# A change to a kernel

A Trainium2 kernel in raw Bass for eight cores. Each change is traced through the code before it is run; then its result is given, and at the end why.

## The inputs

From the reference program:

~~~python
D_MODEL = 1024
BATCH = 1
SEQ = 512
DEPTH = 1
CHUNK = 64
Q_BLOCK = 128
DSA_WIDTH = D_MODEL // 2
DSA_HEAD_DIM = 64
DSA_HEADS = DSA_WIDTH // DSA_HEAD_DIM
IDX_HEADS = 8
IDX_DIM = 64
TOPK_MAX = 256
HG_WIDTH = D_MODEL - DSA_WIDTH
HG_DK = 128
HG_HEADS = HG_WIDTH // HG_DK
HG_DV = HG_WIDTH // HG_HEADS
D_FF = ((8 * D_MODEL // 3 + 255) // 256) * 256
ALPHA = (2.0 * DEPTH) ** 0.25
BETA = (8.0 * DEPTH) ** -0.25
LN_EPS = 1e-5
RMS_EPS = 1e-6
SPLIT_SIZES = (DSA_WIDTH, DSA_WIDTH, DSA_WIDTH, IDX_HEADS * IDX_DIM, IDX_DIM, IDX_HEADS,
               HG_HEADS * HG_DK, HG_HEADS * HG_DK, HG_WIDTH, HG_WIDTH)
D_PROJ = sum(SPLIT_SIZES)
kernel_name = "hybrid_dsa_hgrn2_deepnorm_block"
_drawn_inputs = setup_inputs
def setup_inputs(seed: int = 0) -> dict:
    key = jax.random.key(seed)
    keys = jax.random.split(key, 16)
    f32 = jnp.float32
    x = jax.random.normal(keys[0], (BATCH, SEQ, D_MODEL), f32)
    col_scale = []
    for j, s in enumerate(SPLIT_SIZES):
        col_scale.append(jnp.full((s,), BETA if j in (2, 8) else 1.0, f32))
    col_scale = jnp.concatenate(col_scale)
    w_in = jax.random.normal(keys[1], (DEPTH, D_MODEL, D_PROJ), f32) * (D_MODEL ** -0.5) * col_scale
    w_out = jax.random.normal(keys[2], (DEPTH, D_MODEL, D_MODEL), f32) * (D_MODEL ** -0.5) * BETA
    hg_lb_logits = 0.1 * jax.random.normal(keys[3], (DEPTH + 1, HG_HEADS * HG_DK), f32)
    hg_norm_g = 1.0 + 0.02 * jax.random.normal(keys[4], (DEPTH, HG_WIDTH), f32)
    ln1_g = 1.0 + 0.02 * jax.random.normal(keys[5], (DEPTH, D_MODEL), f32)
    ln1_b = 0.02 * jax.random.normal(keys[6], (DEPTH, D_MODEL), f32)
    w_gate = jax.random.normal(keys[7], (DEPTH, D_MODEL, D_FF), f32) * (D_MODEL ** -0.5) * BETA
    w_up = jax.random.normal(keys[8], (DEPTH, D_MODEL, D_FF), f32) * (D_MODEL ** -0.5) * BETA
    w_down = jax.random.normal(keys[9], (DEPTH, D_FF, D_MODEL), f32) * (D_FF ** -0.5) * BETA
    ln2_g = 1.0 + 0.02 * jax.random.normal(keys[10], (DEPTH, D_MODEL), f32)
    ln2_b = 0.02 * jax.random.normal(keys[11], (DEPTH, D_MODEL), f32)
    return {"x": x, "w_in": w_in, "w_out": w_out, "hg_lb_logits": hg_lb_logits,
            "hg_norm_g": hg_norm_g, "ln1_g": ln1_g, "ln1_b": ln1_b, "w_gate": w_gate,
            "w_up": w_up, "w_down": w_down, "ln2_g": ln2_g, "ln2_b": ln2_b}
def setup_inputs(seed=0):
    import zlib
    import numpy as np
    out = dict(_drawn_inputs(seed))
    spreads = {}
    factors = {'hg_lb_logits': 3.249,
     'hg_norm_g': 8.0,
     'ln1_g': 2.694,
     'ln1_b': 2.732,
     'ln2_g': 2.921,
     'ln2_b': 2.83}
    for name, (base, spread) in spreads.items():
        noise = np.random.default_rng([zlib.crc32(name.encode()), seed]).standard_normal(out[name].shape)
        drawn = base * np.exp(spread * noise) if base else spread * noise
        out[name] = __import__('jax').numpy.asarray(drawn.astype(out[name].dtype))
    for name, factor in factors.items():
        out[name] = (out[name] * factor).astype(out[name].dtype)
    return out
~~~

## The kernel

This version passes the check below. Parts that the changes do not touch are left out, as marked.

~~~python
from contextlib import ExitStack
import concourse.bass as bass
from concourse import mybir
F32 = mybir.dt.float32
F32R = mybir.dt.float32r
I32 = mybir.dt.int32
ALU = mybir.AluOpType
ACT = mybir.ActivationFunctionType
CORES = 8
P = 128
SEQ, D = 512, 1024
OWN = SEQ // CORES
PRIOR = SEQ - OWN
TILES = SEQ // P
KT = D // P
HEADS, DH = 8, 64
PAIRS = HEADS // 2
TOPK = 128
HG = 4
CH = 64
PRIOR_CHUNKS = PRIOR // CH
# ... lines 22 to 25 left out
IDX_SCALE = (64 ** -0.5) * (8 ** -0.5)
# ... lines 27 to 29 left out
LEVELS = [32, 16, 8, 4, 2, 1]
NL = len(LEVELS)
# ... lines 32 to 34 left out
OWN_COLUMNS = ((1536, 2120), (0, 3656))
OUT_TILES = [4, 5, 6, 7, 0, 1, 2, 3]
# ... lines 37 to 44 stand in the diff
         + [("value", 3144, 0), ("value", 3144, 1)]
         + [("in", "dv", 1280, 256)]
         + [("out", i) for i in range(KT // 2)]
         + [("ffn", c, i) for c in range(len(CHUNKS)) for i in range(KT // ffn_tiles(c))]
# ... lines 49 to 54 stand in the diff
OUT0 = SLABS.index(("out", 0))
DOWN0 = SLABS.index(("down", 0))
# ... lines 57 to 63 stand in the diff
    if SLABS[m][:3] == ("in", "dk", 768):
        FREED.append((RING, DECAYED))
    if SLABS[m][:3] == ("in", "dv", 1024):
# ... lines 67 to 69 left out
    if SLABS[m][:3] == ("in", "dv", 1280):
        FREED += [(RING + 4 + i, m) for i in range(4)]
PLACES = RING + 8
# ... lines 73 to 82 stand in the diff
X1T_BANK = (7, 4, 2, 3)
AT_BANK = [2 * (h // 4) + h % 2 for h in range(HEADS)]
# ... lines 85 to 113 left out
def array_of(n):
    def name(m):
        kind = SLABS[m][0]
        return "ik" if SLABS[m][1] == "ik" else "in" if kind in ("own", "value") else kind
    return name(n), sum(1 for m in range(n) if name(m) == name(n))
def build(nc, xT, x_own, absent, columns, ln1_g, ln1_b, ln2_g, ln2_b, slabs, out):
    with ExitStack() as ctx:
        def sem(name):
            return ctx.enter_context(nc.semaphore(name))
        top = [16512]
        def at(name, shape, dt, offset):
            return nc.alloc_sbuf_tensor_at(name, shape, dt, offset=offset)
# ... lines 126 to 134 left out
        ident = keep("ident", [P, P])
        level_mask = keep("level_mask", [P, NL, CH // 2], I32)
        dist = keep("dist", [P, SEQ])
        gone = keep("gone", [P, SEQ])
# ... lines 139 to 146 left out
        iw2 = keep("iw2", [P, PAIRS])
# ... lines 148 to 151 left out
        chunk_sum = keep("chunk_sum", [P, HG, PRIOR_CHUNKS])
# ... lines 153 to 159 left out
        xT_hi = keep("xT_hi", [P, KT, SEQ], F32R)
        xT_lo = keep("xT_lo", [P, KT, SEQ], F32R)
        raw_at = top[0]
        ring = keep("ring", [P, RING, 2048])
# ... lines 164 to 169 stand in the diff
        kkT = keep("kkT", [P, HG, SEQ])
        G_at = top[0]
        GT = keep("GT", [P, HG, SEQ])
        yT_at = top[0]
# ... lines 174 to 181 left out
        ik2_at = top[0]
        ik2 = keep("ik2", [P, SEQ])
        score_at = top[0]
        score = keep("score", [P, SEQ])
        hq_at = top[0]
        hqT = keep("hqT", [P, HG, OWN])
        kk_own = keep("kk_own", [P, HG, OWN])
        G_own = keep("G_own", [P, HG, OWN])
        qgT = keep("qgT", [P, HG, OWN])
# ... lines 191 to 197 stand in the diff
        x_raw = at("x_raw", [P, KT, SEQ], F32, kk_at)
        keep_state = at("keep_state", [P, SEQ], F32, bm_at)
# ... lines 200 to 205 stand in the diff
        ik_hi = at("ik_hi", [P, SEQ], F32R, bm_at + 4096)
        iq_parts = at("iq_parts", [P, PAIRS, 2, OWN], F32R, bm_at + 6144)
        iq_hi = at("iq_hi", [P, PAIRS, OWN], F32R, score_at)
        own_n = at("own_n", [P, 512], F32, bm_at + 2048)
        x1 = at("x1", [P, 512], F32, hq_at + 2048)
# ... lines 211 to 220 left out
        ps = ctx.enter_context(nc.psum_tensor("ps", [P, 8, 512], F32))
        x_loaded = [sem(f"x_loaded{i}") for i in range(len(FIRST))]
        slab_loaded = [sem(f"slab_loaded{s}") for s in range(PLACES)]
        first_loaded = [sem(f"first_loaded{i}") for i in range(len(FIRST))]
# ... lines 225 to 230 stand in the diff
        unit_done, unit_out = sem("unit_done"), sem("unit_out")
        own_copied, own_ps, own_out = sem("own_copied"), sem("own_ps"), sem("own_out")
        iw_ready, ik_ready = sem("iw_ready"), sem("ik_ready")
        ik_hi_done, ik_lo_done, iq_step = sem("ik_hi_done"), sem("ik_lo_done"), sem("iq_step")
        idx_done, rel_done, acc_done, acc_shifted = (sem(s) for s in ("idx_done", "rel_done", "acc_done", "acc_shifted"))
        topk_step, mask_ready, mask_spread, bias_ready = (
            sem(s) for s in ("topk_step", "mask_ready", "mask_spread", "bias_ready"))
        lb_step, lb_exp = sem("lb_step"), sem("lb_exp")
        f_done, kk_done, ln_done, G_done = sem("f_done"), sem("kk_done"), sem("ln_done"), sem("G_done")
        suffix, own_kept, R_done, R_exp, kd_mul = (sem(s) for s in ("suffix", "own_kept", "R_done", "R_exp", "kd_mul"))
        prior_ps, prior_out = sem("prior_ps"), sem("prior_out")
        lev_sub, lev_exp, lev_mul, lev_ps, A_step = (
            sem(s) for s in ("lev_sub", "lev_exp", "lev_mul", "lev_ps", "A_step"))
        qg_exp, qg_mul = sem("qg_exp"), sem("qg_mul")
        A_hi_done, A_lo_done = sem("A_hi_done"), sem("A_lo_done")
# ... lines 246 to 253 left out
        stats_done, stats_spread = sem("stats_done"), sem("stats_spread")
        x1T_ps, x1T_act, x1T_dve, x1_step = sem("x1T_ps"), sem("x1T_act"), sem("x1T_dve"), sem("x1_step")
        silu_done, h_done, h_ps, hT_out = (sem(s) for s in ("silu_done", "h_done", "h_ps", "hT_out"))
        last_step, stored = sem("last_step"), sem("stored")
        block = ctx.enter_context(nc.Block())
        def raw(n):
            s = slot_of(n)
            return ring[:, s, :] if s < RING else more[s - RING][:]
# ... lines 262 to 276 stand in the diff
        @block.sync
        def _(sp):
            def load(n):
                before = FREED[n][1]
                if before == DECAYED:
                    sp.wait_ge(kd_mul, 1)
                elif before == LOGITS:
                    sp.wait_ge(qk_done, 2)
                elif before == TURNED:
                    sp.wait_ge(pT_done, PAIRS)
                elif before is not None:
                    wait_used(sp, before)
# ... lines 289 to 300 stand in the diff
            sp.dma_start(gone[0:OWN, :], absent.partition_broadcast(OWN).rearrange("p a s -> p (a s)")
# ... lines 302 to 312 stand in the diff
                                 v[:, 512 * half:512 * (half + 1)].partition_broadcast(OWN).rearrange("p a d -> p (a d)")
                                 ).then_inc(par_loaded, 16)
            for n in range(parameters[0], NS):
                load(n)
            sp.wait_ge(last_step, 2)
            sp.dma_start(out[:, 0:256], x1[:, 0:256]).then_inc(stored, 16)
            sp.wait_ge(stored, 32)
        @block.tensor
        def _(pe):
            mm, turn = nc.tensor.matmul, nc.tensor.transpose
            def three(o, a_hi, a_lo, b_hi, b_lo, first, end):
                mm(o, a_hi, b_hi, start=first, stop=False)
                mm(o, a_hi, b_lo, start=False, stop=False)
                return mm(o, a_lo, b_hi, start=False, stop=end)
            def keep_warm(count):
                for _ in range(count):
# ... lines 329 to 343 stand in the diff
                if kind == "y":
                    pe.wait_ge(A_lo_done, 1)
                    for part in range(2):
                        for i in range(TILES):
                            c = slice(i * 512 + (2 * u + part) * P, i * 512 + (2 * u + part + 1) * P)
                            last = three(ps[:, j % 2, 256 * part:256 * part + 256], hi[:, c], lo[:, c],
# ... lines 350 to 358 stand in the diff
                        for kt in range(KT):
                            c = slice(kt * 256, kt * 256 + 256)
                            last = three(ps[:, j % 2, 256 * part:256 * part + 256], xT_hi[:, kt, i * P:(i + 1) * P],
                                         xT_lo[:, kt, i * P:(i + 1) * P], hi[:, c], lo[:, c], kt == 0, kt == KT - 1)
                else:
                    for kt in tiles:
                        c = slice((2 * kt + u) * P, (2 * kt + u + 1) * P)
                        last = three(ps[:, j % 2, :], hi[:, c], lo[:, c], xT_hi[:, kt, :], xT_lo[:, kt, :],
                                     kt == 0, kt == KT - 1)
                if KT - 1 in tiles:
# ... lines 369 to 389 stand in the diff
                    for half in range(2):
                        last = mm(ps[OWN * half:OWN * (half + 1), o_bank, 0:cols], stationary,
                                  raw(n)[:, (2 * kk + half) * cols:(2 * kk + half + 1) * cols],
                                  start=first and kk == 0, stop=end and kk == len(rows) - 1)
                last.then_inc(slab_used, 1)
            def own_products(p, parts=range(KT // 2)):
# ... lines 396 to 401 stand in the diff
            def own_turned(p):
                pe.wait_ge(own_copied, p + 1)
                if p:
                    pe.wait_ge(own_out, HQ + 1)
                for g in range(4):
                    last = turn(ps[:, 3, g * P:(g + 1) * P], own_n[:, g * P:(g + 1) * P], ident[:])
                last.then_inc(own_ps, 1)
            def four_heads(keys, h0, done):
                for h in range(h0, h0 + 4):
                    a, b = DH * (h % 2), OWN * AT_HALF[h]
                    last = mm(ps[b:b + OWN, 4 + AT_BANK[h], :], own_q[a:a + DH, h // 2, :], keys(a, h // 2),
# ... lines 413 to 433 left out
            def levels():
# ... lines 435 to 439 left out
                for l, m in enumerate(LEVELS):
                    bank, c = (6, 256 + 128 * l) if l < 2 else (7, 128 * (l - 2))
                    for h in range(HG):
                        X = E[:, l, h, :]
# ... lines 444 to 480 left out
            def weighted_values(g):
                pe.wait_ge(pT_out, 2 * (g // 2) + 2)
                bank = 4 if g < 2 else 7
                pe.wait_ge(masked, 1 if g < 2 else PAIRS)
                pe.wait_ge(unit_out, OF_KIND["dv"][1 if g < 2 else 3] + 1)
                for j in range(TILES):
                    for h in (2 * g, 2 * g + 1):
                        b, q = OWN * (h % 2), OWN * AT_HALF[h]
                        last = mm(ps[b:b + OWN, bank, (g % 2) * OWN:(g % 2 + 1) * OWN], vN[:, j, h * DH:(h + 1) * DH],
                                  pT[:, AT_BANK[h], j, q:q + OWN], start=(j == 0), stop=(j == TILES - 1))
                last.then_inc(pv_done, 1)
            def mix(i):
# ... lines 493 to 496 left out
                    pe.wait_ge(aT_out, i - 1)
                beside(MIX_BANK, OUT0 + i, 512, [(hgT if i < 2 else aT)[:, kt % 4, :] for kt in OUT_TILES[2 * i:2 * i + 2]],
# ... lines 499 to 516 stand in the diff
            unit(dk[3])
            unit(dv[0])
# ... lines 519 to 555 left out
            def turn_hidden(c):
# ... lines 557 to 559 left out
                for b in range(CHUNKS[c][1] // P):
                    last = turn(ps[:, 4 + c % 2, OWN * b:OWN * (b + 1)], h_n[OWN:P, c % 2, b * P:(b + 1) * P],
# ... lines 562 to 573 left out
        def _(act):
            def cp(o, i, scale=1.0):
                return nc.scalar.activation(o, i, ACT.Copy, scale=scale)
# ... lines 577 to 609 stand in the diff
                    c = 256 * (g // 2)
                    if g == 0:
                        act.wait_ge(mask_ready, 1)
                    cp(vN[:, 2 * u:2 * u + 2, c:c + 256], src.rearrange("p (i f) -> p i f", i=2)).then_inc(unit_out, 1)
                else:
                    cp(yT[:, 2 * g:2 * g + 2, :], src.rearrange("p (i f) -> p i f", i=2)).then_inc(unit_out, 1)
            def own_copy(p):
                wait_used(act, OWN_SLABS[(p + 1) * KT // 2 - 1])
# ... lines 618 to 622 left out
            def to_heads(p, scale):
# ... lines 624 to 626 left out
                cp(own_q[:], turned_of(p), scale).then_inc(own_out, 1)
            def exps(g):
                act.wait_ge(masked, g + 1)
                nc.scalar.activation(probs[:, g, :], probs[:, g, :], ACT.Exp, bias=nmax[:, g:g + 1], scale=-1.0,
                                     accum_out=rsum[:, g:g + 1]).then_inc(exp_done, 1)
# ... lines 632 to 653 stand in the diff
                    act.wait_ge(acc_done, g - 1)
# ... lines 655 to 667 stand in the diff
            nc.scalar.activation(qgT[:], G_own[:], ACT.Exp).then_inc(qg_exp, 1)
            own_copy(1)
            act.wait_ge(lev_sub, 2 * NL)
            nc.scalar.activation(E[:], E[:], ACT.Exp).then_inc(lev_exp, 1)
            out_of(dk[2])
# ... lines 673 to 682 stand in the diff
            cp(AT[0:OWN, 3, :, :].rearrange("p h t -> p (h t)"), ps[0:OWN, 5, 256:512]).then_inc(prior_out, 1)
            act.wait_ge(prior_out, 1)
# ... lines 685 to 698 stand in the diff
            turned_p(1)
            wait_used(act, VALUE0 + 1)
            for g in range(2):
                last = nc.scalar.activation(o_sq[:, g, :], ps[:, 6, g * P:(g + 1) * P], ACT.Square,
                                            accum_out=o_rms[:, g:g + 1])
            last.then_inc(sq_done, 1)
# ... lines 705 to 754 left out
            act.dma_start(out[:, 256:512], x1[:, 256:512]).then_inc(stored, 16)
        @block.vector
        def _(dve):
# ... lines 758 to 766 stand in the diff
                                ).then_inc(lo_done, 1)
            V.memset(eps_ln[:], LN_EPS)
            V.memset(eps_rms[:], RMS_EPS)
# ... lines 770 to 784 stand in the diff
            V.tensor_tensor(lb_e[:], lb_l, lb_m[:].unsqueeze(1).broadcast_to([P, 2, HG]), ALU.subtract).then_inc(lb_step, 1)
            dve.wait_ge(lb_exp, 1)
            V.tensor_tensor(lb_m[:], lb_e[:, 0, :], lb_e[:, 1, :], ALU.add).then_inc(lb_step, 1)
            dve.wait_ge(lb_step, 3)
            V.reciprocal(lb_m[:], lb_m[:]).then_inc(lb_step, 1)
            dve.wait_ge(lb_step, 4)
# ... lines 791 to 803 stand in the diff
            dve.wait_ge(iq_step, 1)
            for odd in range(2):
                rows = slice(OWN * odd, OWN * (odd + 1))
# ... lines 807 to 813 stand in the diff
                if g == 0:
                    ins = V.tensor_scalar(acc[:], rel[:, 0, :], iw2[:, 0:1], None, ALU.mult)
                else:
                    dve.wait_ge(acc_done, g)
                    ins = V.scalar_tensor_tensor(out=acc[:], in0=rel[:, g % 2, :], scalar=iw2[:, g:g + 1], in1=acc[:],
                                                 op0=ALU.mult, op1=ALU.add)
                ins.then_inc(acc_done, 1)
            dve.wait_ge(acc_shifted, 1)
            dve.wait_ge(consts_ready, 1)
            V.tensor_tensor(score[0:OWN, :], acc[0:OWN, :], half_sum[0:OWN, :], ALU.add).then_inc(topk_step, 1)
            dve.wait_ge(topk_step, 1)
            dve.wait_ge(gone_loaded, 16)
            V.scalar_tensor_tensor(out=score[0:OWN, :], in0=gone[0:OWN, :], scalar=NEG, in1=score[0:OWN, :],
# ... lines 827 to 832 stand in the diff
                    dve.wait_ge(topk_step, t + 2)
                    if t % 2 == 0:
                        V.max(out=top8[0:OWN, :], in_=score[0:OWN, :]).then_inc(topk_step, 1)
                    else:
# ... lines 837 to 889 stand in the diff
                V.tensor_tensor_reduce(out=probs[:, g, :], in0=ps[:, 4 + g, :], in1=probs[:, g, :], scale=-1.0,
                                       scalar=3.0e38, op0=ALU.add, op1=ALU.min, accum_out=nmax[:, g:g + 1]
                                       ).then_inc(masked, 1)
            for g in range(PAIRS):
                dve.wait_ge(exp_done, g + 1)
# ... lines 895 to 901 stand in the diff
                                ).then_inc(o_normed, 1)
            dve.wait_ge(o_turned, 1)
            dve.wait_ge(hg_scaled, HG)
            V.tensor_tensor(hgT[:].rearrange("p h t -> p (h t)"), ps[:, 6, 256:512],
                            hgT[:].rearrange("p h t -> p (h t)"), ALU.mult).then_inc(r_step, 1)
            def residual(s):
                wait_used(dve, (OUT0 + KT // 2, NS)[s] - 1)
# ... lines 909 to 953 left out
        def _(pool):
# ... lines 955 to 974 left out
            g.tensor_tensor(xo[:], xT_hi[:, :, PRIOR:SEQ].bitcast(F32), xT_lo[:, :, PRIOR:SEQ].bitcast(F32), ALU.add
                            ).then_inc(xo_ready, 1)
            then(g.iota(dist[:], pattern=[[-1, SEQ]], base=PRIOR, channel_multiplier=1,
                        allow_small_or_imprecise_dtypes=True))
            then(g.tensor_scalar(dist[OWN:P, :], dist[OWN:P, :], -float(OWN), None, ALU.add))
            then(g.tensor_scalar(score[:], dist[:], 0.0, None, ALU.max))
            then(g.tensor_scalar(dist[:], dist[:], -1.0, 0.0, ALU.mult, ALU.max))
# ... lines 982 to 988 stand in the diff
                g.tensor_scalar(kkT[:, h, :], GT[:, h, :], -1.0, 1.0, ALU.mult, ALU.add).then_inc(kk_done, 1)
            G4 = GT[:].rearrange("p h (c t) -> p h c t", t=CH)
            pool.wait_ge(suffix, PRIOR_CHUNKS)
            pool.wait_ge(own_kept, 2)
            for h in range(HG):
# ... lines 994 to 999 stand in the diff
                ref = G1[:, :, m - 1:m].broadcast_to([P, HG * CH // (2 * m), m])
                g.tensor_tensor(e1, ref, G1, ALU.subtract).then_inc(lev_sub, 1)
                g.tensor_tensor(e2, G2, ref, ALU.subtract).then_inc(lev_sub, 1)
            pool.wait_ge(R_exp, 1)
            g.tensor_tensor(kkT[:, :, 0:PRIOR], GT[:, :, 0:PRIOR], kkT[:, :, 0:PRIOR], ALU.mult).then_inc(kd_mul, 1)
# ... lines 1005 to 1031 left out
    shared.update((k, np.ascontiguousarray(v)) for k, v in rows.items())
# ... lines 1033 to 1039 left out
        own = tokens[OWN * c:OWN * (c + 1)]
# ... lines 1041 to 1051 left out
~~~

## The check

Each version is built for the chip and then run in the instruction-level simulator with its race detector on. The run must end, and the outputs must be finite and agree with the reference within bounds. A version can fail by a data race, a semaphore race, a deadlock, NaN or inf, wrong values, a read of memory that it has not written, or a refusal by the build. The simulator fills memory that was never written with NaN and refuses most reads of bytes that still belong to an earlier tile.

## Change 1, to the kernel above

~~~diff
--- before.py
+++ after.py
@@ -37,8 +37,8 @@
 FFN_TILES = [0, 1, 4, 5, 2, 3, 6, 7]
 def ffn_tiles(c):
     return 2 * 512 // CHUNKS[c][1]
-SLABS = ([("in", "hf", 2632, 256), ("in", "ik", 2048, 72)]
-         + [("own", 0, 0), ("own", 0, 1), ("in", "hf", 2888, 256), ("own", 0, 2), ("own", 0, 3)]
+SLABS = ([("value", 2632, 0), ("value", 2632, 1), ("in", "ik", 2048, 72)]
+         + [("own", 0, i) for i in range(KT // 2)]
          + [("in", "dk", 512, 256)]
          + [("own", 1, i) for i in range(KT // 2)]
          + [("in", "dk", 768, 256), ("in", "dv", 1024, 256), ("x", "y", 0, 256), ("x", "y", 1, 256)]
@@ -49,6 +49,7 @@
          + [("down", q) for q in range(FT // 2)])
 NS = len(SLABS)
 NDOWN = FT // 2
+HF_SLABS = [0, 1]
 SPLIT = [n for n, s in enumerate(SLABS) if s[0] in ("in", "x")]
 OWN_SLABS = [n for n, s in enumerate(SLABS) if s[0] == "own"]
 VALUE0 = SLABS.index(("value", 3144, 0))
@@ -57,7 +58,7 @@
 FFN_SLABS = [[n for n, s in enumerate(SLABS) if s[:2] == ("ffn", c)] for c in range(len(CHUNKS))]
 RING = 11
 DECAYED, LOGITS, TURNED = "decayed", "logits", "turned"
-USED = sorted(range(NS), key=lambda n: n + 2.5 * (n == SPLIT[2]))
+USED = list(range(NS))
 FREED = [(s, None) for s in range(RING)]
 for m in USED:
     FREED.append((FREED[m][0], m))
@@ -73,10 +74,11 @@
 def slot_of(n):
     return FREED[n][0]
 def loaded(n):
-    return 16 * sum(1 for m in range(1, n + 1) if slot_of(m) == slot_of(n))
+    return 16 * sum(1 for m in range(len(HF_SLABS), n + 1) if slot_of(m) == slot_of(n))
 UNITS = [(k, u, SLABS[n][1]) for k, n in enumerate(SPLIT) for u in range(2 if SLABS[n][3] == 256 else 1)]
 OF_KIND = {kind: [j for j, v in enumerate(UNITS) if v[2] == kind] for _, _, kind in UNITS}
 NU = len(UNITS)
+IK_BANK, IW_BANK = 4, 5
 MIX_BANK, DOWN_BANK = 5, 6
 FIRST = [(0, 1), (1, 2), (2, 4), (4, 6), (6, 8)]
 PIECE_OF = [i for i, (a, b) in enumerate(FIRST) for _ in range(a, b)]
@@ -164,6 +166,7 @@
         ring_lo = at("ring_lo", [P, RING, 2048], F32R, raw_at)
         w_hi_at = top[0]
         w_hi = keep("w_hi", [P, 2, 2048], F32R)
+        w_hi_flat = w_hi[:].rearrange("p k c -> p (k c)")
         xo_at = top[0]
         xo = keep("xo", [P, KT, OWN])
         kk_at = top[0]
@@ -191,7 +194,7 @@
         AT_at = top[0]
         AT = keep("AT", [P, TILES, HG, OWN])
         AT_lo = at("AT_lo", [P, TILES, HG * OWN], F32R, AT_at)
-        AT_hi = at("AT_hi", [P, TILES, HG * OWN], F32R, ik2_at)
+        AT_hi = at("AT_hi", [P, TILES, HG * OWN], F32R, hq_at)
         o_rms = keep("o_rms", [P, 2])
         hgT = keep("hgT", [P, HG, OWN])
         aT = keep("aT", [P, PAIRS, OWN])
@@ -200,6 +203,7 @@
         rel = at("rel", [P, 2, SEQ], F32, v_at)
         acc = at("acc", [P, SEQ], F32, v_at + 4096)
         half_sum = at("half_sum", [P, SEQ], F32, v_at + 6144)
+        ik_w = at("ik_w", [P, KT * P], F32R, yT_at)
         E = at("E", [P, NL, HG, OWN], F32, yT_at)
         pT = at("pT", [P, PAIRS, TILES, P], F32, kk_at)
         ik_lo = at("ik_lo", [P, SEQ], F32R, ik2_at)
@@ -225,6 +229,7 @@
         first_hi, first_lo = sem("first_hi"), sem("first_lo")
         small_loaded, gone_loaded, res_loaded, par_loaded = (
             sem(s) for s in ("small_loaded", "gone_loaded", "res_loaded", "par_loaded"))
+        hf_done, hf_out, iw_done = sem("hf_done"), sem("hf_out"), sem("iw_done")
         hi_done, lo_done, slab_used = sem("hi_done"), sem("lo_done"), sem("slab_used")
         const_step, ident_ready, consts_ready = sem("const_step"), sem("ident_ready"), sem("consts_ready")
         xT_hi_done, xT_lo_done, xo_ready = (sem(s) for s in ("xT_hi_done", "xT_lo_done", "xo_ready"))
@@ -262,15 +267,21 @@
         def wait_slab(eng, n):
             eng.wait_ge(slab_loaded[slot_of(n)], loaded(n))
         def wait_used(eng, n):
-            if n in SPLIT:
+            if n in HF_SLABS:
+                eng.wait_ge(hf_done, HG)
+            elif n == SPLIT[0]:
+                eng.wait_ge(iw_done, 1)
+            elif n in SPLIT:
                 eng.wait_ge(unit_done, sum(1 for k, _, _ in UNITS if SPLIT[k] <= n))
             else:
-                eng.wait_ge(slab_used, sum(1 for m in range(n + 1) if m not in SPLIT))
+                eng.wait_ge(slab_used, sum(1 for m in range(n + 1) if m not in SPLIT and m not in HF_SLABS))
         def ik_raw(n):
             return raw(n)[:, 0:KT * 72].rearrange("p (k c) -> p k c", c=72)[:, :, 0:DH]
         def ik_parts(w):
-            v = w[:, 0:KT * P].rearrange("p (k c) -> p k c", c=P)
+            v = w.rearrange("p (k c) -> p k c", c=P)
             return v[:, :, 0:DH], v[:, :, DH:P]
+        def unit_bank(j):
+            return IK_BANK if UNITS[j][2] == "ik" else j % 2
         def blocks(t, m):
             v = t.rearrange("p h (b t) -> p (h b) t", t=2 * m)
             return v[:, :, 0:m], v[:, :, m:2 * m]
@@ -289,12 +300,12 @@
                 name, row = array_of(n)
                 size = slabs[name].shape[2]
                 sp.dma_start(raw(n)[:, 0:size], slabs[name][row]).then_inc(slab_loaded[slot_of(n)], 16)
-            first = slabs[array_of(0)[0]][0]
+            name, row = array_of(0)
             for i, (a, b) in enumerate(FIRST):
-                sp.dma_start(raw(0)[:, 256 * a:256 * b], first[:, 256 * a:256 * b]).then_inc(first_loaded[i], 16)
+                c = slice(512 * (a % 4), 512 * (a % 4 + b - a))
+                sp.dma_start(raw(a // 4)[:, c], slabs[name][row + a // 4][:, c]).then_inc(first_loaded[i], 16)
                 sp.dma_start(x_raw[:, a:b, :], xT[:, a:b, :]).then_inc(x_loaded[i], 16)
             sp.dma_start(small_t[:], columns).then_inc(small_loaded, 16)
-            load(1)
             own_rows, parameters = ([n for n, f in enumerate(FREED[:NS]) if f[1] == e] for e in (LOGITS, VALUE0 + 1))
             for n in range(2, OWN_SLABS[KT // 2]):
                 load(n)
@@ -302,11 +313,10 @@
                          ).then_inc(gone_loaded, 16)
             for n in range(OWN_SLABS[KT // 2], own_rows[0]):
                 load(n)
-            sp.wait_ge(lev_ps, 1)
-            sp.dma_start(x1[:], x_own).then_inc(res_loaded, 16)
             for n in range(own_rows[0], parameters[0]):
                 load(n)
             sp.wait_ge(unit_done, OF_KIND["y"][3] + 1)
+            sp.dma_start(x1[:], x_own).then_inc(res_loaded, 16)
             for t, v in ((g1, ln1_g), (b1, ln1_b), (g2, ln2_g), (b2, ln2_b)):
                 for half in range(2):
                     sp.dma_start(t[OWN * half:OWN * (half + 1), :],
@@ -329,15 +339,10 @@
                     mm(ps[:, 1, 0:P], ident[:], ident[:], start=True, stop=True)
             def unit(j, tiles=range(KT)):
                 k, u, kind = UNITS[j]
-                n = SPLIT[k]
-                s = slot_of(n)
-                if kind == "ik":
-                    wait_slab(pe, n)
-                    pe.wait_ge(xo_ready, 1)
-                    for kt in range(KT):
-                        mm(ps[0:OWN, 4, 0:8], xo[:, kt, :], raw(n)[:, kt * 72 + DH:kt * 72 + 72],
-                           start=kt == 0, stop=kt == KT - 1)
-                pe.wait_ge(lo_done, k)
+                s = slot_of(SPLIT[k])
+                pe.wait_ge(lo_done, k + 1)
+                if kind == "dk":
+                    pe.wait_ge(hf_out, HG)
                 if j >= 2:
                     pe.wait_ge(unit_out, j - 1)
                 hi, lo = w_hi[:, k % 2, :], ring_lo[:, s, :]
@@ -350,9 +355,9 @@
                                          AT_hi[:, i, :], AT_lo[:, i, :], i == 0, i == TILES - 1)
                 elif kind == "ik":
                     for kt in range(KT):
-                        both = hi[:, kt * P:(kt + 1) * P]
-                        mm(ps[:, j % 2, :], both, xT_hi[:, kt, :], start=kt == 0, stop=False)
-                        last = mm(ps[:, j % 2, :], both, xT_lo[:, kt, :], start=False, stop=kt == KT - 1)
+                        both = ik_w[:, kt * P:(kt + 1) * P]
+                        mm(ps[:, IK_BANK, :], both, xT_hi[:, kt, :], start=kt == 0, stop=False)
+                        last = mm(ps[:, IK_BANK, :], both, xT_lo[:, kt, :], start=False, stop=kt == KT - 1)
                 elif kind == "dv":
                     for part in range(2):
                         i = 2 * u + part
@@ -369,21 +374,30 @@
                     last.then_inc(unit_done, 1)
             def first_units():
                 for kt in range(KT):
-                    for u in range(2):
-                        c = slice((2 * kt + u) * P, (2 * kt + u + 1) * P)
-                        if u == 0:
-                            pe.wait_ge(first_hi, PIECE_OF[kt] + 1)
-                            pe.wait_ge(xT_hi_done, kt + 1)
-                        mm(ps[:, u, :], w_hi[:, 0, c], xT_hi[:, kt, :], start=kt == 0, stop=False)
-                    for u in range(2):
-                        c = slice((2 * kt + u) * P, (2 * kt + u + 1) * P)
-                        if u == 0:
-                            pe.wait_ge(first_lo, PIECE_OF[kt] + 1)
-                            pe.wait_ge(xT_lo_done, kt + 1)
-                        mm(ps[:, u, :], ring_lo[:, 0, c], xT_hi[:, kt, :], start=False, stop=False)
-                        last = mm(ps[:, u, :], w_hi[:, 0, c], xT_lo[:, kt, :], start=False, stop=kt == KT - 1)
+                    c = [slice(512 * kt + P * h, 512 * kt + P * (h + 1)) for h in range(HG)]
+                    low = ring_lo[:, kt // 4, :]
+                    cl = [slice(512 * (kt % 4) + P * h, 512 * (kt % 4) + P * (h + 1)) for h in range(HG)]
+                    pe.wait_ge(first_hi, PIECE_OF[kt] + 1)
+                    pe.wait_ge(xT_hi_done, kt + 1)
+                    if kt < KT - 1:
+                        for h in range(HG):
+                            mm(ps[:, h, :], w_hi_flat[:, c[h]], xT_hi[:, kt, :], start=kt == 0, stop=False)
+                    pe.wait_ge(first_lo, PIECE_OF[kt] + 1)
+                    pe.wait_ge(xT_lo_done, kt + 1)
+                    for h in range(HG):
                         if kt == KT - 1:
-                            last.then_inc(unit_done, 1)
+                            mm(ps[:, h, :], w_hi_flat[:, c[h]], xT_hi[:, kt, :], start=False, stop=False)
+                        mm(ps[:, h, :], low[:, cl[h]], xT_hi[:, kt, :], start=False, stop=False)
+                        last = mm(ps[:, h, :], w_hi_flat[:, c[h]], xT_lo[:, kt, :], start=False, stop=kt == KT - 1)
+                        if kt == KT - 1:
+                            last.then_inc(hf_done, 1)
+            def index_weights():
+                wait_slab(pe, SPLIT[0])
+                pe.wait_ge(xo_ready, 1)
+                for kt in range(KT):
+                    last = mm(ps[0:OWN, IW_BANK, 0:8], xo[:, kt, :], raw(SPLIT[0])[:, kt * 72 + DH:kt * 72 + 72],
+                              start=kt == 0, stop=kt == KT - 1)
+                last.then_inc(iw_done, 1)
             def beside(o_bank, n, cols, rows, first, end):
                 wait_slab(pe, n)
                 for kk, stationary in enumerate(rows):
@@ -396,6 +410,8 @@
                 pe.wait_ge(xo_ready, 1)
                 if p:
                     pe.wait_ge(own_copied, p)
+                else:
+                    pe.wait_ge(hf_out, HG)
                 for i in parts:
                     beside(2, OWN_SLABS[p * KT // 2 + i], 512, [xo[:, kt, :] for kt in (2 * i, 2 * i + 1)],
                            i == 0, i == KT // 2 - 1)
@@ -499,18 +515,15 @@
                        i == 0, i == KT // 2 - 1)
             pe.wait_ge(ident_ready, 1)
             keep_warm(7)
-            hf, dk, dv, y = (OF_KIND[kind] for kind in ("hf", "dk", "dv", "y"))
+            dk, dv, y = (OF_KIND[kind] for kind in ("dk", "dv", "y"))
             first_units()
             unit(OF_KIND["ik"][0])
-            own_products(0, range(0, 3))
-            unit(hf[2], range(0, 4))
-            own_products(0, range(3, 4))
-            unit(hf[2], range(4, KT))
+            index_weights()
+            own_products(0)
+            unit(dk[0])
             own_turned(0)
-            unit(hf[3])
+            unit(dk[1])
             index()
-            unit(dk[0])
-            unit(dk[1])
             own_products(1)
             unit(dk[2])
             own_turned(1)
@@ -577,33 +590,33 @@
             def split_hi(k):
                 n = SPLIT[k]
                 wait_slab(act, n)
-                if k >= 2:
+                if k >= 3:
                     wait_used(act, SPLIT[k - 2])
+                elif k:
+                    act.wait_ge(hf_done, HG)
                 if SLABS[n][1] == "ik":
-                    ins = cp(ik_parts(w_hi[:, k % 2, :])[0], ik_raw(n))
+                    ins = cp(ik_parts(ik_w[:])[0], ik_raw(n))
                 else:
                     ins = cp(w_hi[:, k % 2, :], raw(n))
                 ins.then_inc(hi_done, 1)
             for i, (a, b) in enumerate(FIRST):
-                cols = slice(256 * a, 256 * b)
+                cols = slice(512 * (a % 4), 512 * (a % 4 + b - a))
                 act.wait_ge(first_loaded[i], 16)
-                cp(w_hi[:, 0, cols], raw(0)[:, cols]).then_inc(first_hi, 1)
+                cp(w_hi[:, a // 4, cols], raw(a // 4)[:, cols]).then_inc(first_hi, 1)
                 act.wait_ge(x_loaded[i], 16)
                 for kt in range(a, b):
                     cp(xT_hi[:, kt, :], x_raw[:, kt, :]).then_inc(xT_hi_done, 1)
-            split_hi(1)
+            split_hi(0)
             act.wait_ge(lb_step, 2)
             nc.scalar.activation(lb_e[:], lb_e[:], ACT.Exp).then_inc(lb_exp, 1)
             def out_of(j):
                 k, u, kind = UNITS[j]
                 act.wait_ge(unit_done, j + 1)
                 g = OF_KIND[kind].index(j)
-                src = ps[:, j % 2, :]
+                src = ps[:, unit_bank(j), :]
                 if kind == "ik":
-                    cp(ik2[0:OWN, :], ps[0:OWN, j % 2, :])
-                    cp(half_sum[0:OWN, :], ps[OWN:P, j % 2, :]).then_inc(unit_out, 1)
-                elif kind == "hf":
-                    nc.scalar.activation(kkT[:, g, :], src, ACT.Sigmoid).then_inc(unit_out, 1)
+                    cp(ik2[0:OWN, :], src[0:OWN, :])
+                    cp(half_sum[0:OWN, :], src[OWN:P, :]).then_inc(unit_out, 1)
                 elif kind == "dk":
                     cp(kT[:, g, :], src).then_inc(unit_out, 1)
                 elif kind == "dv":
@@ -632,22 +645,27 @@
             def turned_p(g):
                 act.wait_ge(pT_done, g + 1)
                 cp(pT[:, g, :, :].rearrange("p j q -> p (j q)"), ps[:, 2 + g % 2, :]).then_inc(pT_out, 1)
-            hf, dk, dv, y = (OF_KIND[kind] for kind in ("hf", "dk", "dv", "y"))
-            out_of(hf[0])
-            out_of(hf[1])
-            split_hi(2)
+            dk, dv, y = (OF_KIND[kind] for kind in ("dk", "dv", "y"))
+            for h in range(HG):
+                act.wait_ge(hf_done, h + 1)
+                nc.scalar.activation(kkT[:, h, :], ps[:, h, :], ACT.Sigmoid).then_inc(hf_out, 1)
             out_of(OF_KIND["ik"][0])
+            act.wait_ge(iw_done, 1)
             for half in range(2):
-                last = cp(iw2[OWN * half:OWN * (half + 1), :], ps[0:OWN, 4, half:8:2], IDX_SCALE)
+                last = cp(iw2[OWN * half:OWN * (half + 1), :], ps[0:OWN, IW_BANK, half:8:2], IDX_SCALE)
             last.then_inc(iw_ready, 1)
             act.wait_ge(ik_ready, 2)
             cp(ik_hi[:], ik2[:]).then_inc(ik_hi_done, 1)
+            split_hi(1)
+            for h in range(HG):
+                act.wait_ge(kk_done, h + 1)
+                nc.scalar.activation(GT[:, h, :], GT[:, h, :], ACT.Ln).then_inc(ln_done, 1)
             own_copy(0)
-            out_of(hf[2])
+            out_of(dk[0])
             to_heads(IQ, 1.0)
             cp(hqT[:], turned_of(HQ)).then_inc(own_out, 1)
-            split_hi(3)
-            out_of(hf[3])
+            split_hi(2)
+            out_of(dk[1])
             for g in range(PAIRS):
                 act.wait_ge(idx_done, g + 1)
                 if g >= 2:
@@ -655,13 +673,7 @@
                 nc.scalar.activation(rel[:, g % 2, :], ps[:, 4 + g, :], ACT.Relu).then_inc(rel_done, 1)
             act.wait_ge(acc_done, PAIRS)
             cp(half_sum[0:OWN, :], acc[OWN:P, :]).then_inc(acc_shifted, 1)
-            split_hi(4)
-            for h in range(HG):
-                act.wait_ge(kk_done, h + 1)
-                nc.scalar.activation(GT[:, h, :], GT[:, h, :], ACT.Ln).then_inc(ln_done, 1)
-            out_of(dk[0])
-            out_of(dk[1])
-            split_hi(5)
+            split_hi(3)
             act.wait_ge(R_done, HG)
             nc.scalar.activation(GT[:, :, 0:PRIOR], GT[:, :, 0:PRIOR], ACT.Exp).then_inc(R_exp, 1)
             act.wait_ge(own_kept, 2)
@@ -673,10 +685,8 @@
             to_heads(DQ, DH ** -0.5)
             nc.scalar.activation(hgT[:], turned_of(HGATE), ACT.Silu).then_inc(own_out, 1)
             out_of(dk[3])
-            split_hi(6)
+            split_hi(4)
             out_of(dv[0])
-            act.wait_ge(mask_ready, 2)
-            cp(gone[OWN:P, :], gone[0:OWN, :]).then_inc(mask_spread, 1)
             act.wait_ge(prior_ps, 1)
             cp(AT[:, 0:2, :, :].rearrange("p i h t -> p (i h t)"), ps[:, 4, :])
             cp(AT[:, 2, :, :].rearrange("p h t -> p (h t)"), ps[:, 5, 0:256])
@@ -685,14 +695,16 @@
             act.wait_ge(A_step, 1 + NL)
             cp(AT_hi[:], AT[:].rearrange("p i h t -> p i (h t)")).then_inc(A_hi_done, 1)
             out_of(dv[1])
-            split_hi(7)
+            split_hi(5)
+            act.wait_ge(mask_ready, 2)
+            cp(gone[OWN:P, :], gone[0:OWN, :]).then_inc(mask_spread, 1)
             out_of(y[0])
             exps(0)
             exps(1)
             out_of(y[1])
             exps(2)
             exps(3)
-            split_hi(8)
+            split_hi(6)
             out_of(y[2])
             out_of(y[3])
             turned_p(0)
@@ -758,9 +770,9 @@
             V = nc.vector
             def split_lo(k):
                 n = SPLIT[k]
-                dve.wait_ge(hi_done, k)
+                dve.wait_ge(hi_done, k + 1)
                 if SLABS[n][1] == "ik":
-                    hi, lo = ik_parts(w_hi[:, k % 2, :])
+                    hi, lo = ik_parts(ik_w[:])
                     V.tensor_tensor(lo, ik_raw(n), hi.bitcast(F32), ALU.subtract).then_inc(lo_done, 1)
                     return
                 V.tensor_tensor(ring_lo[:, slot_of(n), :], raw(n), w_hi[:, k % 2, :].bitcast(F32), ALU.subtract
@@ -770,15 +782,15 @@
             for h in range(HEADS):
                 V.memset(neg_slope[OWN * AT_HALF[h]:OWN * AT_HALF[h] + OWN, AT_BANK[h]:AT_BANK[h] + 1], -(2.0 ** -(h + 1)))
             for i, (a, b) in enumerate(FIRST):
-                cols = slice(256 * a, 256 * b)
+                cols = slice(512 * (a % 4), 512 * (a % 4 + b - a))
                 dve.wait_ge(first_hi, i + 1)
-                V.tensor_tensor(ring_lo[:, 0, cols], raw(0)[:, cols], w_hi[:, 0, cols].bitcast(F32), ALU.subtract
+                V.tensor_tensor(ring_lo[:, a // 4, cols], raw(a // 4)[:, cols], w_hi[:, a // 4, cols].bitcast(F32), ALU.subtract
                                 ).then_inc(first_lo, 1)
                 for kt in range(a, b):
                     dve.wait_ge(xT_hi_done, kt + 1)
                     V.tensor_tensor(xT_lo[:, kt, :], x_raw[:, kt, :], xT_hi[:, kt, :].bitcast(F32), ALU.subtract
                                     ).then_inc(xT_lo_done, 1)
-            split_lo(1)
+            split_lo(0)
             dve.wait_ge(small_loaded, 16)
             V.tensor_tensor(lb_m[:], lb_l[:, 0, :], lb_l[:, 1, :], ALU.max).then_inc(lb_step, 1)
             dve.wait_ge(lb_step, 1)
@@ -791,13 +803,30 @@
             V.tensor_tensor(lb[:], lb_e[:, 0, :], lb_m[:], ALU.mult).then_inc(lb_step, 1)
             dve.wait_ge(lb_step, 5)
             V.tensor_scalar(one_lb[:], lb[:], -1.0, 1.0, ALU.mult, ALU.add).then_inc(lb_step, 1)
-            split_lo(2)
             dve.wait_ge(unit_out, OF_KIND["ik"][0] + 1)
             V.tensor_tensor(ik2[OWN:P, :], ik2[0:OWN, :], half_sum[0:OWN, :], ALU.add).then_inc(ik_ready, 1)
             dve.wait_ge(ik_ready, 1)
             V.tensor_tensor(ik2[0:OWN, :], ik2[0:OWN, :], half_sum[0:OWN, :], ALU.add).then_inc(ik_ready, 1)
             dve.wait_ge(ik_hi_done, 1)
             V.tensor_tensor(ik_lo[:], ik2[:], ik_hi[:].bitcast(F32), ALU.subtract).then_inc(ik_lo_done, 1)
+            split_lo(1)
+            G4 = GT[:].rearrange("p h (c t) -> p h c t", t=CH)
+            for h in range(HG):
+                dve.wait_ge(ln_done, h + 1)
+                dve.wait_ge(consts_ready, 1)
+                V.tensor_tensor_scan(out=GT[:, h, :], data0=keep_state[:], data1=GT[:, h, :], initial=0.0,
+                                     op0=ALU.mult, op1=ALU.add).then_inc(G_done, 1)
+            dve.wait_ge(G_done, HG)
+            V.tensor_copy(G_own[:], GT[:, :, PRIOR:SEQ]).then_inc(own_kept, 1)
+            dve.wait_ge(kk_done, HG)
+            V.tensor_copy(kk_own[:], kkT[:, :, PRIOR:SEQ]).then_inc(own_kept, 1)
+            for t, c in enumerate(reversed(range(PRIOR_CHUNKS))):
+                if t == 0:
+                    ins = V.tensor_copy(chunk_sum[:, :, c], G4[:, :, c, CH - 1])
+                else:
+                    dve.wait_ge(suffix, t)
+                    ins = V.tensor_tensor(chunk_sum[:, :, c], chunk_sum[:, :, c + 1], G4[:, :, c, CH - 1], ALU.add)
+                ins.then_inc(suffix, 1)
             dve.wait_ge(own_out, IQ + 1)
             dve.wait_ge(consts_ready, 1)
             V.tensor_copy(iq_hi[:], own_q[:]).then_inc(iq_step, 1)
@@ -807,7 +836,7 @@
                 V.tensor_copy(iq_parts[0:OWN, :, odd, :], iq_hi[rows, :, :]).then_inc(iq_step, 1)
                 V.tensor_tensor(iq_parts[OWN:P, :, odd, :], own_q[rows, :, :], iq_hi[rows, :, :].bitcast(F32), ALU.subtract
                                 ).then_inc(iq_step, 1)
-            split_lo(3)
+            split_lo(2)
             dve.wait_ge(iw_ready, 1)
             for g in range(PAIRS):
                 dve.wait_ge(rel_done, g + 1)
@@ -827,6 +856,23 @@
                                    op0=ALU.mult, op1=ALU.add).then_inc(topk_step, 1)
             dve.wait_ge(topk_step, 2)
             V.tensor_scalar(gone[0:OWN, :], gone[0:OWN, :], FAR, None, ALU.mult).then_inc(mask_ready, 1)
+            def spread_levels():
+                dve.wait_ge(lev_ps, 1)
+                V.copy_predicated(out=AT[OWN:P, TILES - 1, :, :],
+                                  mask=ident[OWN:P, OWN:P].bitcast(I32).unsqueeze(1).broadcast_to([OWN, HG, OWN]),
+                                  data=ps[OWN:P, 6, 0:256].rearrange("p (h t) -> p h t", t=OWN)).then_inc(A_step, 1)
+                for l, m in enumerate(LEVELS):
+                    bank, c = (6, 256 + 128 * l) if l < 2 else (7, 128 * (l - 2))
+                    dve.wait_ge(A_step, l + 1)
+                    dst = AT[OWN:P, TILES - 1, :, :].rearrange("p h (b t) -> p h b t", t=2 * m)[:, :, :, m:2 * m]
+                    msk = level_mask[OWN:P, l, :].rearrange("p (b t) -> p b t", t=m).unsqueeze(1
+                          ).broadcast_to([OWN, HG, CH // (2 * m), m])
+                    src = ps[OWN:P, bank, c:c + 128].rearrange("p (h b t) -> p h b t", h=HG, t=m)
+                    V.copy_predicated(out=dst, mask=msk, data=src).then_inc(A_step, 1)
+            def low_scores():
+                dve.wait_ge(A_hi_done, 1)
+                V.tensor_tensor(AT_lo[:], AT[:].rearrange("p i h t -> p i (h t)"), AT_hi[:].bitcast(F32), ALU.subtract
+                                ).then_inc(A_lo_done, 1)
             taken = [0]
             def select_keys(count):
                 for t in range(taken[0], min(taken[0] + count, TOPK // 4)):
@@ -837,53 +883,24 @@
                         V.match_replace(out=score[0:OWN, :], in_to_replace=top8[0:OWN, :], in_values=score[0:OWN, :],
                                         imm_value=TAKEN).then_inc(topk_step, 1)
                 taken[0] += count
-            select_keys(6)
-            G4 = GT[:].rearrange("p h (c t) -> p h c t", t=CH)
-            for h in range(HG):
-                dve.wait_ge(ln_done, h + 1)
-                dve.wait_ge(consts_ready, 1)
-                V.tensor_tensor_scan(out=GT[:, h, :], data0=keep_state[:], data1=GT[:, h, :], initial=0.0,
-                                     op0=ALU.mult, op1=ALU.add).then_inc(G_done, 1)
+            split_lo(3)
+            select_keys(21)
             split_lo(4)
-            split_lo(5)
-            dve.wait_ge(G_done, HG)
-            V.tensor_copy(G_own[:], GT[:, :, PRIOR:SEQ]).then_inc(own_kept, 1)
-            dve.wait_ge(kk_done, HG)
-            V.tensor_copy(kk_own[:], kkT[:, :, PRIOR:SEQ]).then_inc(own_kept, 1)
-            for t, c in enumerate(reversed(range(PRIOR_CHUNKS))):
-                if t == 0:
-                    ins = V.tensor_copy(chunk_sum[:, :, c], G4[:, :, c, CH - 1])
-                else:
-                    dve.wait_ge(suffix, t)
-                    ins = V.tensor_tensor(chunk_sum[:, :, c], chunk_sum[:, :, c + 1], G4[:, :, c, CH - 1], ALU.add)
-                ins.then_inc(suffix, 1)
+            select_keys(7)
+            spread_levels()
+            select_keys(2)
+            low_scores()
             select_keys(TOPK)
             dve.wait_ge(topk_step, 2 + TOPK // 4)
             dve.wait_ge(mask_ready, 1)
             V.tensor_scalar(score[0:OWN, :], score[0:OWN, :], TAKEN, FAR, ALU.not_equal, ALU.mult).then_inc(bias_ready, 1)
             dve.wait_ge(bias_ready, 1)
             V.tensor_tensor(gone[0:OWN, :], score[0:OWN, :], gone[0:OWN, :], ALU.add).then_inc(mask_ready, 1)
-            split_lo(6)
-            dve.wait_ge(lev_ps, 1)
-            V.copy_predicated(out=AT[OWN:P, TILES - 1, :, :],
-                              mask=ident[OWN:P, OWN:P].bitcast(I32).unsqueeze(1).broadcast_to([OWN, HG, OWN]),
-                              data=ps[OWN:P, 6, 0:256].rearrange("p (h t) -> p h t", t=OWN)).then_inc(A_step, 1)
-            for l, m in enumerate(LEVELS):
-                bank, c = (6, 256 + 128 * l) if l < 2 else (7, 128 * (l - 2))
-                dve.wait_ge(A_step, l + 1)
-                dst = AT[OWN:P, TILES - 1, :, :].rearrange("p h (b t) -> p h b t", t=2 * m)[:, :, :, m:2 * m]
-                msk = level_mask[OWN:P, l, :].rearrange("p (b t) -> p b t", t=m).unsqueeze(1
-                      ).broadcast_to([OWN, HG, CH // (2 * m), m])
-                src = ps[OWN:P, bank, c:c + 128].rearrange("p (h b t) -> p h b t", h=HG, t=m)
-                V.copy_predicated(out=dst, mask=msk, data=src).then_inc(A_step, 1)
-            dve.wait_ge(A_hi_done, 1)
-            V.tensor_tensor(AT_lo[:], AT[:].rearrange("p i h t -> p i (h t)"), AT_hi[:].bitcast(F32), ALU.subtract
-                            ).then_inc(A_lo_done, 1)
             dve.wait_ge(mask_spread, 1)
             for g in range(PAIRS):
                 V.scalar_tensor_tensor(out=probs[:, g, :], in0=dist[:], scalar=neg_slope[:, g:g + 1], in1=gone[:],
                                        op0=ALU.mult, op1=ALU.add).then_inc(bias_ready, 1)
-            split_lo(7)
+            split_lo(5)
             for g in range(PAIRS):
                 dve.wait_ge(qk_done, g // 2 + 1)
                 dve.wait_ge(bias_ready, 2 + g)
@@ -895,7 +912,7 @@
                 V.reciprocal(rinv[:, g:g + 1], rsum[:, g:g + 1]).then_inc(rinv_done, 1)
                 dve.wait_ge(rinv_done, g + 1)
                 V.tensor_scalar(probs[:, g, :], probs[:, g, :], rinv[:, g:g + 1], None, ALU.mult).then_inc(normed, 1)
-            split_lo(8)
+            split_lo(6)
             dve.wait_ge(rms_done, 1)
             for g in range(2):
                 V.tensor_scalar(o_n[:, g, :], ps[:, 6, g * P:(g + 1) * P], o_rms[:, g:g + 1], None, ALU.mult
@@ -982,7 +999,7 @@
             g.tensor_tensor(dist[:], dist[:], score[:], ALU.add).then_inc(consts_ready, 1)
             pool.wait_ge(lb_step, 6)
             for h in range(HG):
-                pool.wait_ge(unit_out, OF_KIND["hf"][h] + 1)
+                pool.wait_ge(hf_out, h + 1)
                 g.tensor_scalar(GT[:, h, :], kkT[:, h, :], one_lb[:, h:h + 1], lb[:, h:h + 1], ALU.mult, ALU.add
                                 ).then_inc(f_done, 1)
                 pool.wait_ge(f_done, h + 1)
@@ -994,6 +1011,7 @@
                 g.tensor_tensor(G4[:, h, 0:PRIOR_CHUNKS, :],
                                 chunk_sum[:, h, :].unsqueeze(2).broadcast_to([P, PRIOR_CHUNKS, CH]),
                                 G4[:, h, 0:PRIOR_CHUNKS, :], ALU.subtract).then_inc(R_done, 1)
+            pool.wait_ge(lo_done, 4)
             for l, m in enumerate(LEVELS):
                 G1, G2 = blocks(G_own[:], m)
                 e1, e2 = blocks(E[:, l, :, :], m)
~~~

### Trace

1. The hunks in order.
- `SLABS`: hf becomes slabs 0 and 1 of kind "value" (2632), ik becomes slab 2, and own rows become 3–6.
- `HF_SLABS`, `USED` natural order, `loaded` from m=2, `IK_BANK, IW_BANK = 4, 5`.
- `w_hi_flat` view; `AT_hi` moves from `ik2_at` to `hq_at`; `ik_w` at `yT_at`.
- Semaphores `hf_done`, `hf_out`, `iw_done`; `wait_used`, `ik_parts`, `unit_bank`.
- SP: first pieces from two slabs; the x1 load is delayed.
- PE: `unit`, `first_units` on banks 0–3, `index_weights` on bank 5, new unit order.
- ACT: split numbering, hf sigmoids, Ln and dk copies earlier, mask spread later.
- DVE: scan and suffix earlier, `spread_levels` and `low_scores` inside the selection.
- Pool: `hf_out` waits, and `wait_ge(lo_done, 4)` before E.

2. Numbering. `SPLIT` is [2,7,12,13,14,15,18], so k=0..6. Units: ik 0; dk 1–4; dv 5,6; y 7–10; dv 11,12. The old list held hf 0,1; ik 2; hf 3,4; dk 5–8, so each unit from dk on shifts by exactly 4 and `j % 2` keeps its parity. The unseen later PE code therefore meets the same banks 0 and 1. `OWN_SLABS` is [3,4,5,6,8,9,10,11], and `VALUE0` stays 16.

3. Ring slots. `FREED[11]=(0,0)`, `[12]=(1,1)`, `[13]=(2,2)`, `[18]=(7,7)`. All split slabs lie below RING, as `ring_lo[:, s, :]` needs. Slab 11 waits `hf_done` 4, its first increment on slot 0's semaphore is 16, and `loaded(11)` from m=2 counts one. Slab 13 in slot 2 has `loaded`=32 (m=2 and 13), matching `load(2)` and `load(13)`. Slab 13 waits `iw_done`; is the ik split finished by then? `index_weights` follows `unit(ik)`, which waited `lo_done` 1, and the Trainium skill's TensorE page says matmuls complete in program order. Closed.

4. First pieces. (0,1)→slab 0, 0:512; (2,4)→1024:2048; (4,6)→slab 1, 0:1024; (6,8)→slab 1, 1024:2048. ACT writes `w_hi[:, a // 4, cols]`; PE reads `w_hi_flat` at 512·kt+128h, so kt=4 lands at 2048, the start of `w_hi[:,1]`. DVE writes `ring_lo[:, a//4]`, and PE reads it at 512·(kt%4)+128h. The host packing of a "value" slab is left out; the two tuples with one column and indices 0,1 fit four row tiles of 512 columns. This cannot be closed from the printed lines.

5. `first_units`. At kt=0 each bank h gets `start=True` from the hi product; at kt=3 all three products accumulate; at kt=7 the hi product moves into the per-head group with `start=False`. Each head has 24 products in its own bank, so no `first_mm` disturbs another. `hf_done` h+1 releases bank h while PE writes h+1. keep_warm's bank 1 data is overwritten by start.

6. Bank reuse after hf. `own_products(0)` (bank 2) waits `hf_out` 4; `unit(dk[0])` (bank 1) does too; dk[1] uses bank 0, later in PE order; `own_turned(0)` uses bank 3, behind the same wait. Is an ACT read of bank 4 or 5 met by `index()`? `index()`'s waits are left out, but its operand iq_parts comes from DVE after `own_out` IQ+1, which ACT raises after `iw2` is copied and bank 4 is emptied. ScalarE's queue is strict FIFO. PE writes bank 5 while ACT reads bank 4: different banks. Closed given index waits for its operands.

7. x_raw covers kkT and GT (16384 bytes). The sigmoid writes kkT[:,0] after `hf_done` 1, which PE reaches only after `xT_lo_done` 8, so both readers of x_raw are done. GT is written after `hf_out`. Closed.

8. `w_hi` reuse. split_hi(1) and (2) wait `hf_done` 4; k=3 waits `unit_done` 3, k=4 waits 5, k=5 waits 7, k=6 waits 9. k=0 touches only `ik_w`. `unit` waits `lo_done` k+1, and `split_lo` waits `hi_done` k+1.

9. `ik_w` against E, both at `yT_at` (4096 and 6144 bytes). Pool writes E only after `lo_done` 4; split_lo(3) follows `hi_done` 4, and split_hi(3) waits `wait_used(SPLIT[1])`, `unit_done` 3, past unit 0. Every reader of `ik_w` precedes. `ik_w` begins where x_raw ends. Other overlays there, if any, are left out.

10. `AT_hi` at `hq_at`: 4·256·4 = 4096 bytes, exactly hqT, kk_own, G_own, qgT at 1024 each. ACT writes it after `prior_ps` 1 and `A_step` 7; `A_step` follows `lev_ps`. So the prior and level products are finished, with the Pool work that fed them. Does the x1 load at `hq_at + 2048` overwrite it too soon? It now follows `unit_done` 11, after all y units; those waited `A_lo_done`, so DVE's read is done. Closed. The old place overlapped score, which is now live, so the move is needed and complete.

11. DVE's early block. The scan waits `ln_done` h+1 and `consts_ready`; ACT's Ln waits `kk_done`, Pool waits `hf_out` and `lb_step` 6, which DVE raises before. G_own follows `G_done` 4 and kk_own `kk_done` 4. The suffix loop runs c=6 down to 0, waiting `suffix` t. Pool changes GT only after `suffix` 7 and `own_kept` 2. No same-engine read lacks its wait.

12. Selection counts. Steps 0–20, 21–27, 28–29, 30–31 make 32 = TOPK//4; step t waits t+2; the end waits 34. `taken` reaches 30 before the last call. Values match the unbroken run.

13. Deadlock, early part. ACT: Ln, own_copy(0), dk[0], IQ, split_hi(2), dk[1], rel. PE: own rows, dk[0] (`lo_done` 2), own_turned(0), dk[1] (`unit_out` 1), index. DVE raises `lo_done` 2 before its scans and needs `own_out` after them; ACT's Ln stands before its own_copy. No cycle. dk[2] needs `lo_done` 3, raised before the rel loop.

14. Deadlock, late part. Pool's `lo_done` 4 needs split_lo(3), after acc and `gone`, none of which needs E. ACT's `lev_sub` 12 follows split_hi(3) and R_exp; Pool's R_done precedes its new wait. dv[0] needs `unit_out` 4, which ACT gives after E's exp. spread_levels needs `lev_ps`; before it DVE has raised `lo_done` 5. low_scores needs `A_hi_done`; ACT reaches it after `A_step` 7 and no longer waits `mask_ready` 2 first. Then DVE finishes the mask, ACT spreads it, and y[0] has `lo_done` 5 and `A_lo_done`. y[2] needs `lo_done` 6, after the bias lines, whose mask spread ACT issues before `out_of(y[0])`. No cycle.

15. Half of kT (dk[0] and dk[1]) is now written before the index scores. Its address is left out. It was already live together with E and the final mask, and the printed index buffers lie at `v_at`, `bm_at`, score and ik2. vN's first write still waits `mask_ready` 1. Nothing printed conflicts.

16. SP. The x1 load only moves later and `residual` runs after the y units; loads 24 and up wait as before. No added `keep` grows SBUF.

17. Weighing. No printed fault survives. The riskiest new access is `AT_hi` over the own-block buffers, closed by `act.wait_ge(A_step, 1 + NL)` with `prior_ps`, and by the x1 load behind `unit_done` 11. What remains open is the unseen value packing, other overlays at `yT_at`, kT's address and `index()`'s waits. The forecast is a pass.

Verdict before the run: it passes the check (chance of passing: 85 in 100).

### Result

The version passed the check. It also gave the right result on a Trainium2 chip.

## Why change 1 passed

A near version failed with a data race:

~~~text
RaceCondition: Single-core race (core 0)
WRITE(ring_73) without proper synchronization with prior op READ(ring_73) which is PE instruction #120, but this WRITE is only synchronized with PE instructions through #119. The current op is SDMA packets on HWDGE queue of SP (qSPDynamicHW) engines 0,1,2,3,4,5,6,7,8,9,10,11,12,13,14,15 (#23 on engine 0).
Prior Instruction I-414 :  PE Matmult wait:S[xo_ready]>=1 out=[dt.float32@ps_set+2560:[[4096, 64], [1, 8]]] in=[dt.float32@ring_73_set+4160:[[22528, 128], [1, 8]], dt.float32@xo_76_set:[[512, 128], [1, 64]]] start_tensor_calc=True stop_tensor_calc=False tile_size=(128, 64) tile_position=(0, 0) 
[cut]
~~~

From that version to this one:

~~~diff
--- before.py
+++ after.py
@@ -75,5 +75,5 @@
     return FREED[n][0]
 def loaded(n):
-    return 16 * sum(1 for m in range(1, n + 1) if slot_of(m) == slot_of(n))
+    return 16 * sum(1 for m in range(len(HF_SLABS), n + 1) if slot_of(m) == slot_of(n))
 UNITS = [(k, u, SLABS[n][1]) for k, n in enumerate(SPLIT) for u in range(2 if SLABS[n][3] == 256 else 1)]
 OF_KIND = {kind: [j for j, v in enumerate(UNITS) if v[2] == kind] for _, _, kind in UNITS}
@@ -195,5 +195,5 @@
         AT = keep("AT", [P, TILES, HG, OWN])
         AT_lo = at("AT_lo", [P, TILES, HG * OWN], F32R, AT_at)
-        AT_hi = at("AT_hi", [P, TILES, HG * OWN], F32R, ik2_at)
+        AT_hi = at("AT_hi", [P, TILES, HG * OWN], F32R, hq_at)
         o_rms = keep("o_rms", [P, 2])
         hgT = keep("hgT", [P, HG, OWN])
@@ -270,4 +270,6 @@
             if n in HF_SLABS:
                 eng.wait_ge(hf_done, HG)
+            elif n == SPLIT[0]:
+                eng.wait_ge(iw_done, 1)
             elif n in SPLIT:
                 eng.wait_ge(unit_done, sum(1 for k, _, _ in UNITS if SPLIT[k] <= n))
@@ -312,9 +314,8 @@
             for n in range(OWN_SLABS[KT // 2], own_rows[0]):
                 load(n)
-            sp.wait_ge(lev_ps, 1)
-            sp.dma_start(x1[:], x_own).then_inc(res_loaded, 16)
             for n in range(own_rows[0], parameters[0]):
                 load(n)
             sp.wait_ge(unit_done, OF_KIND["y"][3] + 1)
+            sp.dma_start(x1[:], x_own).then_inc(res_loaded, 16)
             for t, v in ((g1, ln1_g), (b1, ln1_b), (g2, ln2_g), (b2, ln2_b)):
                 for half in range(2):
~~~

The change puts the ik slab in ring slot 2 and moves its last reader into `index_weights`, which runs after `unit(OF_KIND["ik"][0])`. Slab 13 reloads slot 2, since `FREED[13]` is (2, 2), so its DMA must wait for `index_weights`. The line that ensures this is `eng.wait_ge(iw_done, 1)` under `elif n == SPLIT[0]`, fed by `last.then_inc(iw_done, 1)`.

The near version lacks that branch. Slab 2 falls into `n in SPLIT` and gets `unit_done` 1, raised by the last ik matmul. The message fits exactly: PE is synchronized through #119, while #120 reads ring element 4160 = 2·2048 + 64 (slot 2, column DH) into PS element 2560 = 5·512, `IW_BANK`, at kt 0. The reader is named. The writer is an SP load into slot 2 whose last knowledge of PE is #119, and slab 13's is the first load that waits for `unit_done` 1: with one product per warm-up step, 7 + 96 + 16 = 119 matmuls end with the last ik product. In the old kernel the index-weight products stood before the ik products in one `unit`, so `unit_done` covered them.

The rule comes from the code and the message, with the Trainium skill's in-order matmul completion making one increment on the last product enough.

The other three hunks also matter, not run alone. Counting from m = 1 makes `loaded(12)` 32 where slot 1's semaphore gets 16, a likely hang. `AT_hi` at `ik2_at` would overwrite the live `score`. The old x1 load would land in the new `AT_hi`.

The trace in hindsight. Step 3 decided it: it put slab 13's refill of slot 2 behind `iw_done` and checked that the ik split is finished by then. Step 10 closed the `AT_hi` move and the x1 load together. Its counts hold: `loaded(13)` is 32, `unit_done` 11, selection 21+7+2+2 = 32.

Left-out lines carried steps 4 (value packing), 6 (`index()` waits), 9 (other overlays at `yT_at`) and 15 (address of `kT`); step 10 also leans on unseen level products. The pass settles packing and finds no race in the rest; the chip run agrees in its result.

To carry over. When a slab's last reader moves behind the instruction whose semaphore frees its ring slot, check that the slot's reload waits on the new last reader, and that its load count skips slabs counted on other semaphores.
